# A change to a kernel

A Trainium2 kernel in raw Bass. Each change is traced through the code before it is run; then its result is given, and at the end why.

## The inputs

From the reference program:

~~~python
D_MODEL = 1024
BATCH = 1
SEQ = 512
DEPTH = 2
DEC_BATCH = 8
DEC_SEQ = 8
PAST_LEN = 2048
PAGE_SIZE = 128
N_MIXERS = 2
N_MLSTM = (DEPTH + 1) // 2
N_SWA = DEPTH // 2
MLSTM_HEADS = 4
MLSTM_DV = D_MODEL // MLSTM_HEADS
MLSTM_DK = MLSTM_DV // 2
MLSTM_CHUNK = 64
SWA_HEAD_DIM = 64
SWA_HEADS = D_MODEL // SWA_HEAD_DIM
SWA_KV_HEADS = 4
SWA_GROUP = SWA_HEADS // SWA_KV_HEADS
WINDOW = 128
ROT_DIM = SWA_HEAD_DIM // 4
ROPE_THETA = 500000.0
D_FF = 2816
CONV_W = 3
EPS = 1e-6
kernel_name = 'hybrid_mlstm_swa_convglu_step'
_drawn_inputs = setup_inputs
def setup_inputs(seed: int = 0) -> dict:
    key = jax.random.key(seed)
    ks = jax.random.split(key, 24)
    f32 = jnp.float32
    nrm = lambda k, shape, s: jax.random.normal(k, shape, f32) * s
    w_buf = min(WINDOW, PAST_LEN)
    mlstm_in_width = 2 * MLSTM_HEADS * MLSTM_DK + 2 * MLSTM_HEADS * MLSTM_DV + 2 * MLSTM_HEADS
    swa_in_width = (SWA_HEADS + 2 * SWA_KV_HEADS) * SWA_HEAD_DIM
    b_gates = jnp.concatenate([
        nrm(ks[0], (N_MLSTM, MLSTM_HEADS), 0.1),
        3.0 + nrm(ks[1], (N_MLSTM, MLSTM_HEADS), 0.1)], axis=-1)
    return {
        'x_prompt': nrm(ks[2], (BATCH, SEQ, D_MODEL), 1.0),
        'x_sample': nrm(ks[3], (DEC_BATCH, DEC_SEQ, D_MODEL), 1.0),
        'state_mlstm_C': nrm(ks[4], (N_MLSTM, DEC_BATCH, MLSTM_HEADS, MLSTM_DK, MLSTM_DV), 0.1),
        'state_mlstm_n': nrm(ks[5], (N_MLSTM, DEC_BATCH, MLSTM_HEADS, MLSTM_DK), 0.5),
        'state_mlstm_m': nrm(ks[6], (N_MLSTM, DEC_BATCH, MLSTM_HEADS), 1.0),
        'cache_swa_k': nrm(ks[7], (N_SWA, DEC_BATCH, w_buf, SWA_KV_HEADS, SWA_HEAD_DIM), 1.0),
        'cache_swa_v': nrm(ks[8], (N_SWA, DEC_BATCH, w_buf, SWA_KV_HEADS, SWA_HEAD_DIM), 1.0),
        'state_ffn_conv': nrm(ks[9], (DEPTH, DEC_BATCH, CONV_W - 1, D_FF), 1.0),
        'norm_mix': 1.0 + nrm(ks[10], (DEPTH, D_MODEL), 0.02),
        'norm_ffn': 1.0 + nrm(ks[11], (DEPTH, D_MODEL), 0.02),
        'w_mlstm_in': nrm(ks[12], (N_MLSTM, D_MODEL, mlstm_in_width), D_MODEL ** -0.5),
        'b_mlstm_gates': b_gates,
        'mlstm_head_norm': 1.0 + nrm(ks[13], (N_MLSTM, MLSTM_HEADS * MLSTM_DV), 0.02),
        'w_mlstm_out': nrm(ks[14], (N_MLSTM, MLSTM_HEADS * MLSTM_DV, D_MODEL), (MLSTM_HEADS * MLSTM_DV) ** -0.5),
        'w_swa_qkv': nrm(ks[15], (N_SWA, D_MODEL, swa_in_width), D_MODEL ** -0.5),
        'swa_q_norm': 1.0 + nrm(ks[16], (N_SWA, SWA_HEAD_DIM), 0.02),
        'swa_k_norm': 1.0 + nrm(ks[17], (N_SWA, SWA_HEAD_DIM), 0.02),
        'swa_sinks': nrm(ks[18], (N_SWA, SWA_HEADS), 0.5),
        'w_swa_out': nrm(ks[19], (N_SWA, SWA_HEADS * SWA_HEAD_DIM, D_MODEL), (SWA_HEADS * SWA_HEAD_DIM) ** -0.5),
        'w_ffn_up': nrm(ks[20], (DEPTH, D_MODEL, 2 * D_FF), D_MODEL ** -0.5),
        'ffn_conv_w': nrm(ks[21], (DEPTH, CONV_W, D_FF), CONV_W ** -0.5),
        'ffn_conv_b': nrm(ks[22], (DEPTH, D_FF), 0.02),
        'w_ffn_down': nrm(ks[23], (DEPTH, D_FF, D_MODEL), D_FF ** -0.5),
    }
def setup_inputs(seed=0):
    import zlib
    import numpy as np
    out = dict(_drawn_inputs(seed))
    spreads = {}
    factors = {'mlstm_head_norm': 4.544,
     'swa_q_norm': 8.0,
     'swa_k_norm': 2.834,
     'swa_sinks': 64.0,
     'ffn_conv_b': 4.068}
    for name, (base, spread) in spreads.items():
        noise = np.random.default_rng([zlib.crc32(name.encode()), seed]).standard_normal(out[name].shape)
        drawn = base * np.exp(spread * noise) if base else spread * noise
        out[name] = __import__('jax').numpy.asarray(drawn.astype(out[name].dtype))
    for name, factor in factors.items():
        out[name] = (out[name] * factor).astype(out[name].dtype)
    return out
~~~

## The kernel

This version passes the check below. Parts that the changes do not touch are left out, as marked.

~~~python
import concourse.bass as bass
from concourse import mybir
from contextlib import ExitStack
D = 1024
SEQ = 512
NB, TB = 8, 8
NS = NB * TB
T = SEQ + NS
HALF = T // 2
KD = D // 128
FF = 2816
KF = FF // 128
TT = 5
ROWS = [128, 128, 128, 128, NS]
# ... lines 15 to 19 left out
WSCALE = 64.0
NEG = -1.0e30
KEYS = WIN + NS
RING = 4
# ... lines 24 to 27 left out
SEGS = [("qk", 8), ("v", 8), ("o", 8), ("mout", 8), ("up0", 44), ("down0", 32),
        ("qkv", 12), ("sout", 8), ("up1", 44), ("down1", 32)]
SEG0 = {}
_n = 0
for _name, _count in SEGS:
    SEG0[_name] = _n
    _n += _count
UNITS = _n
DOWN_K = [6, 6, 5, 5]
CONST = [("ident", 128), ("ones", 128), ("eps", 1), ("sel", 4 * 128), ("cmask", 128), ("bmask", NS), ("blk", NB),
# ... lines 38 to 49 left out
def build(nc, I, O):
# ... lines 51 to 53 left out
    with ctx:
# ... lines 55 to 57 left out
        def sem(name):
            return ctx.enter_context(nc.semaphore(name))
        C = sb("C", [128, NKEPT])
        ident16 = sb("ident16", [128, 128], bf16)
        xT = sb("xT", [128, KD, T])
# ... lines 63 to 65 left out
        wH = sb("wH", [128, RING, 1024], f16)
        wL = sb("wL", [128, RING, 1024], f16)
        pff = sb("pff", [128, KF, 40])
        pd = sb("pd", [128, KD, 5])
        convO = sb("convO", [128, 2, NCO, KF])
# ... lines 71 to 76 left out
        ident, ones, eps = const("ident"), const("ones"), const("eps")
# ... lines 78 to 137 left out
        both = ExitStack()
# ... lines 139 to 167 left out
        hH = sb("hH", [128, KF, T], f16, into=ph)
        hL = sb("hL", [128, KF, T], f16, into=ph)
# ... lines 170 to 172 left out
        crow = sb("crow", [NCO * KF // 4, 2, 512], into=ph)
        ytok = sb("ytok", [128, TT, D], into=ph)
        ph.close()
        both.close()
        PS = ctx.enter_context(nc.psum_tensor("PS", [128, 8, 512], f32))
        def pair(p):
            return PS[:, 2 * p:2 * p + 2, 0:HALF]
        def halves(ap):
            return ap.rearrange("p (a b) -> p a b", a=2)
        dI, dC, dMask = sem("dI"), sem("dC"), sem("dMask")
        dX = [sem(f"dX{tt}") for tt in range(TT)]
        dRows, dGate, dMisc = sem("dRows"), sem("dGate"), sem("dMisc")
        staged = [sem(f"staged{i}") for i in range(RING)]
        hi_ready, lo_ready, unit_used = sem("hi_ready"), sem("lo_ready"), sem("unit_used")
        x_tr = sem("x_tr")
        par_tr, par_in = sem("par_tr"), sem("par_in")
        masks_in = sem("masks_in")
        out_done, y_out = sem("out_done"), sem("y_out")
        chA, chV = sem("act_chain"), sem("dve_chain")
# ... lines 192 to 197 left out
        nrm = {s: sem("norm_" + s) for s in ("ps", "rs", "tmp", "hi", "lo")}
        free = {s: sem(s + "_free") for s in ("qk", "v", "o", "qkv")}
        tile_done = {s: sem(s + "_tile_done") for s in ("v", "qkv")}
        gsem = {s: sem("gate_" + s) for s in ("w_hi", "w_lo", "ps", "in", "softplus", "scans", "rows", "tr", "cols", "m_out", "kt", "kw", "kts", "exps", "parts")}
        hsem = {s: sem("head_" + s) for s in ("r", "d", "s", "ss", "es", "ws", "nraw", "nq", "q", "e", "w", "kwm", "u", "c", "num", "cs", "csi",
                                              "sq", "z", "f", "t", "g", "hi", "lo", "pad", "ntr", "nin", "so")}
        dC0 = [sem("dC0a"), sem("dC0b")]
        c_out = [sem("c_outa"), sem("c_outb")]
        asem = {s: sem("attn_" + s) for s in ("sq", "rss", "rs", "rope", "tr", "trA", "trV", "s", "m", "e", "p", "t",
                                              "pt", "o", "os", "ob", "oh", "ol", "cz", "kz")}
        dKV = sem("dKV")
        ff = [{s: sem(f"ffn{i}_{s}") for s in ("hist", "gate", "tail", "acc", "half", "conv", "u",
# ... lines 210 to 215 stand in the diff
        pads = sem("pads")
        block = ctx.enter_context(nc.Block())
        def unit(name, i, u):
            n0 = SEG0[name]
            return n0 + 4 * i + u, u % RING, n0 // RING + i + u // RING
        def ahead(n):
            return n[0] + RING, n[1], n[2] + 1
        def split_act(act, n):
            num, slot, turn = n
            act.wait_ge(staged[slot], (turn + 1) * 16)
            if not (isinstance(num, int) and num < RING):
                act.wait_ge(unit_used, num - (RING - 1))
            nc.scalar.activation(wH[:, slot, :], stage[:, slot, :], ACT.Copy, scale=WSCALE).then_inc(hi_ready, 1)
        def split_dve(dve, n):
            num, slot, turn = n
            dve.wait_ge(hi_ready, num + 1)
            nc.vector.scalar_tensor_tensor(out=wL[:, slot, :], in0=stage[:, slot, :], scalar=WSCALE,
                                           in1=wH[:, slot, :], op0=ALU.mult,
                                           op1=ALU.subtract).then_inc(lo_ready, 1)
        THREE = [(0, 0), (0, 1), (1, 0)]
# ... lines 236 to 241 left out
        def hidden(b, k):
            return (hH, hL)[b][:, k, :]
        def fm_unit(pe, n, ks, xs, out, first, last, k_wait=None, done=True, at=0):
            num, slot, _ = n
            pe.wait_ge(lo_ready, num + 1)
            w = (wH, wL)
            for j, k in enumerate(ks):
                if k_wait is not None:
                    k_wait(k)
                for a, b in THREE:
                    for hf in range(2):
                        m = nc.tensor.matmul(out[:, hf, :], w[a][:, slot, 128 * (at + j):128 * (at + j + 1)],
                                             xs(b, k)[:, HALF * hf:HALF * (hf + 1)],
                                             start=(first and j == 0 and (a, b) == THREE[0]),
                                             stop=(last and j == len(ks) - 1 and (a, b) == THREE[2]))
            if done:
                m.then_inc(unit_used, 1)
        def pe_fm_seg(pe, name, ready, bank_wait=None, xs=normed):
            with pe.Fori(0, 2) as i:
                for u in range(4):
                    if bank_wait is not None:
                        bank_wait(u)
                    pe.wait_ge(free[name] if name in free else res[name][0], 4 * i + u + 1)
                    fm_unit(pe, unit(name, i, u), range(KD), xs, pair(u), True, True,
# ... lines 266 to 270 left out
        def tm_product(tt, x, w, first, last):
            for out, cols in tm_parts(tt):
                m = nc.tensor.matmul(out, x, w[:, cols], start=first, stop=last, skip_group_check=True)
            return m
        def tm_done(eng, name, c, tt):
            if tt < TT - 1:
                eng.wait_ge(tile_done[name], (TT - 1) * c + tt + 1)
            else:
                eng.wait_ge(unit_used, SEG0[name] + 4 * c + 4)
        SX = {"mout": 4, "sout": 4, "down0": 2, "down1": 2}
        def pe_norm(pe, i, name):
            pe.wait_ge(res[name][1], 2 + KD)
            for hf in range(2):
                m = nc.tensor.matmul(PS[:, 6 + hf, 0:HALF], ones, sqsum[:, HALF * hf:HALF * (hf + 1)],
                                     start=True, stop=True)
            m.then_inc(nrm["ps"], 1)
        def act_rstd(act, i):
            act.preload_act_table_set("natural_log_exp_and_others")
            act.wait_ge(nrm["ps"], i + 1)
            link("A", act, nc.scalar.activation(halves(rstd[:, :]), pair(3), ACT.Ln, bias=eps, scale=1.0 / D))
            nc.scalar.activation(rstd[:, :], rstd[:, :], ACT.Exp, scale=-0.5).then_inc(nrm["rs"], 1)
        def act_norm(act, i):
            act_rstd(act, i)
            for k in range(KD):
                act.wait_ge(nrm["tmp"], KD * i + k + 1)
                nc.scalar.activation(hnH[:, k, :], ntmp[:, k % 2, :], ACT.Copy).then_inc(nrm["hi"], 1)
        def dve_norm(dve, i, row):
# ... lines 298 to 302 left out
            for k in range(KD):
                if k >= 2:
                    dve.wait_ge(nrm["lo"], KD * i + k - 1)
                nc.vector.scalar_tensor_tensor(out=ntmp[:, k % 2, :], in0=xT[:, k, :], scalar=pd[:, k, row:row + 1],
# ... lines 307 to 311 left out
        def residual(dve, name, m, p):
            nc.vector.scalar_tensor_tensor(out=halves(xT[:, m, :]), in0=pair(p), scalar=1.0 / WSCALE,
                                           in1=halves(xT[:, m, :]), op0=ALU.mult, op1=ALU.add).then_inc(res[name][0], 1)
        def act_tile(act, name, i, row, m, buf):
            act.wait_ge(res[name][0], m + 1 + SX[name])
            nc.scalar.activation(zH[:, m, :], xT[:, m, :], ACT.Copy, scale=pd[:, m, row:row + 1]).then_inc(nrm["hi"], 1)
            act.wait_ge(res[name][1], m + 1)
            nc.scalar.activation(ntmp[:, buf, :], xT[:, m, :], ACT.Square).then_inc(nrm["tmp"], 1)
        def dve_tile(dve, name, i, row, m, buf):
            dve.wait_ge(nrm["hi"], m + KD * i + 1)
            nc.vector.scalar_tensor_tensor(out=zL[:, m, :], in0=xT[:, m, :], scalar=pd[:, m, row:row + 1],
                                           in1=zH[:, m, :], op0=ALU.mult, op1=ALU.subtract).then_inc(nrm["lo"], 1)
            dve.wait_ge(nrm["tmp"], m + KD * i + 1)
            dve.wait_ge(res[name][1], m + 2)
            nc.vector.tensor_tensor(sqsum[:, :], sqsum[:, :], ntmp[:, buf, :], ALU.add).then_inc(res[name][1], 1)
        def dve_fm_res(dve, name, i, row, pairs=(0, 1, 2, 3)):
            link("V", dve, nc.vector.memset(sqsum[:, :], 0.0))
            with dve.Fori(0, 2) as it:
                for u in range(4):
                    n = unit(name, it, u)
                    dve.wait_ge(unit_used, n[0] + 1)
                    residual(dve, name, 4 * it + u, pairs[u])
# ... lines 334 to 344 left out
        CONV_ROWS = NCO * KF // 4
        def pe_ffn(pe, L):
            up, down, f = f"up{L}", f"down{L}", ff[L]
            def up_two(i, first=False):
                for s in range(2):
                    pe.wait_ge(f["gate"], 2 * i + s + 1)
                    fm_unit(pe, unit(up, i, 2 * s), range(KD), scaled_x, pair(2 * s), True, True,
# ... lines 352 to 358 left out
                    fm_unit(pe, unit(up, i, 2 * s + 1), range(KD), scaled_x, pair(2 * s + 1), True, True)
            from_ = ("mout", "sout")[L]
            pe.wait_ge(res[from_][0], SX[from_] + 5)
            up_two(0, True)
            with pe.Fori(1, KF // 2) as i:
                up_two(i)
            pe.wait_ge(f["u"], 2 + KF - 1)
            def two(i, name=down):
                for s in range(2):
                    pe.wait_ge(res[name][0], 2 * i + s + 1)
                    k0 = 0
                    for u in range(4):
                        n = SEG0[name] + 8 * i + 4 * s + u, u, None
                        fm_unit(pe, n, range(k0, k0 + DOWN_K[u]), hidden, pair(s), u == 0, u == 3,
                                k_wait=(lambda k: pe.wait_ge(f["hL"], k + 3)) if s == 0 else None)
                        k0 += DOWN_K[u]
            if L == 0:
                with pe.Fori(0, 3) as i:
                    two(i)
                two(3)
                return
            pe.wait_ge(f["tail"], KF)
            pe.wait_ge(f["gate"], 2 + KF)
            for lay in range(2):
                rows = convO[:, lay, :, :].rearrange("p c t -> p (c t)")
                for g in range(4):
                    m = nc.tensor.transpose(PS[0:CONV_ROWS, 4 + lay, 128 * g:128 * (g + 1)],
# ... lines 386 to 392 stand in the diff
                    fm_unit(pe, (SEG0[down] + 4 * m + u, u, None), range(k0, k0 + DOWN_K[u]), hidden, pair(m % 2),
                            u == 0, u == 3, k_wait=(lambda k: pe.wait_ge(f["hL"], k + 3)) if m == 0 else None)
                    k0 += DOWN_K[u]
                if m:
# ... lines 397 to 420 stand in the diff
            with act.Fori(0, KF // 2) as i:
                for s in range(2):
                    t = 2 * i + s
                    ng, nu = unit(up, i, 2 * s), unit(up, i, 2 * s + 1)
                    act.wait_ge(f["gate"], t + 3)
                    nc.scalar.activation(acc[:, s, 0:CC], G[:, s, 2:GC], ACT.Identity, bias=pff[:, t, 38 + L:39 + L],
                                         scale=pff[:, t, 32 + 3 * L + 2:33 + 3 * L + 2]).then_inc(f["acc"], 1)
                    split_act(act, ahead(ng))
                    act.wait_ge(f["conv"], t + 3)
                    nc.scalar.activation(acc[:, s, 0:CC], acc[:, s, 0:CC], ACT.Gelu).then_inc(f["gelu"], 1)
                    split_act(act, ahead(nu))
                    act.wait_ge(f["h32"], t + 3)
                    nc.scalar.activation(hH[:, t, :], h32[:, s, :], ACT.Copy).then_inc(f["hH"], 1)
            def down_two(i):
                for s in range(2):
                    for u in range(4):
                        v = 4 * s + u
                        split_act(act, (SEG0[down] + 8 * i + v + RING, u, (SEG0[down] + v) // 4 + 2 * i + 1))
                    act_tile(act, down, 2, 1, 2 * i + s, s)
            if L == 0:
                for i in range(4):
                    down_two(i)
                return
            act.wait_ge(ctr, 1)
            for lay in range(2):
                nc.scalar.activation(crow[:, lay, :], PS[0:CONV_ROWS, 4 + lay, :], ACT.Copy).then_inc(cin, 1)
            for m in range(KD):
                for u in range(4):
                    if m < KD - 1:
# ... lines 450 to 456 stand in the diff
                return a.rearrange("p (b c) -> p b c", c=TB)
            def rows(a):
                return a.rearrange("p (b c) -> p b c", c=2 + TB)
            dve.wait_ge(nrm["rs"], 2 * L + 2)
            with dve.Fori(0, KF // 2) as i:
                for s in range(2):
                    t = 2 * i + s
                    ng, nu = unit(up, i, 2 * s), unit(up, i, 2 * s + 1)
                    dve.wait_ge(f["hist"], t + 1)
                    dve.wait_ge(unit_used, ng[0] + 1)
                    ps = pair(2 * s)
                    for out, a, b in ((G[:, s, 2:2 + HALF], ps[:, 0, :], rstd[:, 0:HALF]),
                                      (G[:, s, 2 + HALF:2 + SEQ], ps[:, 1, 0:SEQ - HALF], rstd[:, HALF:SEQ]),
                                      (rows(G[:, s, 2 + SEQ:GC])[:, :, 2:2 + TB], blocks(ps[:, 1, SEQ - HALF:HALF]),
                                       blocks(rstd[:, SEQ:T]))):
                        last = nc.vector.scalar_tensor_tensor(out=out, in0=a, scalar=1.0 / WSCALE, in1=b,
# ... lines 473 to 475 left out
                    nc.vector.scalar_tensor_tensor(
                        out=acc[:, s, 0:CC], in0=G[:, s, 0:CC], scalar=pff[:, t, 32 + 3 * L:33 + 3 * L],
                        in1=acc[:, s, 0:CC], op0=ALU.mult, op1=ALU.add).then_inc(f["half"], 1)
                    dve.wait_ge(f["half"], t + 1)
                    nc.vector.scalar_tensor_tensor(
                        out=acc[:, s, 0:CC], in0=G[:, s, 1:1 + CC], scalar=pff[:, t, 33 + 3 * L:34 + 3 * L],
                        in1=acc[:, s, 0:CC], op0=ALU.mult, op1=ALU.add).then_inc(f["conv"], 1)
                    split_dve(dve, ahead(ng))
                    dve.wait_ge(unit_used, nu[0] + 1)
                    dve.wait_ge(f["hL"], t + 1)
                    nc.vector.scalar_tensor_tensor(out=halves(h32[:, s, :]), in0=pair(2 * s + 1), scalar=1.0 / WSCALE,
# ... lines 487 to 497 left out
            def two(i):
                for s in range(2):
                    for u in range(4):
                        v = 4 * s + u
                        split_dve(dve, (SEG0[down] + 8 * i + v + RING, u, None))
                    dve.wait_ge(unit_used, SEG0[down] + 8 * i + 4 * s + 4)
                    residual(dve, down, 2 * i + s, s)
                    dve_tile(dve, down, 2, 1, 2 * i + s, s)
            if L == 0:
                with dve.Fori(0, 3) as i:
                    two(i)
                two(3)
                return
            for m in range(KD):
# ... lines 512 to 522 stand in the diff
            pool.wait_ge(pads, L + 1)
            with pool.Fori(0, KF // 2) as i:
                for s in range(2):
                    t = 2 * i + s
                    pool.wait_ge(f["conv"], t + 1)
                    nc.gpsimd.tensor_copy(
                        G[:, s, 2 + SEQ:GC].rearrange("p (b c) -> p b c", c=2 + TB)[:, :, 0:2],
                        pff[:, t, 16 * L:16 * L + 16].rearrange("p (b c) -> p b c", c=2)).then_inc(f["hist"], 1)
                    pool.wait_ge(f["gate"], t + 3)
                    nc.gpsimd.tensor_copy(convO[:, L, 0:2, t], G[:, s, SEQ:SEQ + 2])
                    nc.gpsimd.tensor_copy(
# ... lines 534 to 551 left out
        def group_evac(act, g):
# ... lines 553 to 555 left out
            if kind == "cache":
                J, b = divmod(4 * args, NB)
                m = nc.scalar.activation(KcT[:, J, b:b + 4, :], ps, ACT.Copy)
            elif kind == "q":
                c, tt = args
                if tt < 4:
                    m = nc.scalar.activation(qTT[:, c, :, 128 * tt:128 * (tt + 1)], ps, ACT.Copy, scale=qwT[:, 0:1])
                else:
                    m = nc.scalar.activation(qS[:, c, :, :].rearrange("p b (g t) -> p g b t", t=TB),
                                             ps[:, :, 0:NS].rearrange("p g (b t) -> p g b t", t=TB), ACT.Copy,
                                             scale=qwT[:, 0:1])
            else:
                m = nc.scalar.activation(kTT[:, :, 128 * args:128 * args + ROWS[args]], ps[:, 0:2, 0:ROWS[args]],
                                         ACT.Copy)
# ... lines 570 to 573 left out
        def qkv_part(c, tt, part):
            src, cols = tm_parts(tt)[part]
            c0 = 512 * QKV[c]
            if c == 0:
                return src, qtok[0:ROWS[tt], tt, c0 + cols.start:c0 + cols.stop], cols
            dst = qtok[0:ROWS[tt], tt, c0:c0 + 512].rearrange("p (g a d) -> p a g d", a=2, d=HD)
            if tt < TT - 1:
                return src.rearrange("p (a g d) -> p a g d", a=2, d=HD), dst, cols
            return src.rearrange("p (g d) -> p g d", d=HD), dst[:, part], cols
# ... lines 583 to 595 left out
        def _(pe):
            def square_sums(tt):
# ... lines 598 to 601 left out
                lo, hi = 128 * tt, 128 * tt + ROWS[tt]
                for a, b in ((lo, min(hi, HALF)), (max(lo, HALF), hi)):
                    if a >= b:
                        continue
                    for k in range(KD):
                        m = nc.tensor.matmul(PS[:, 6 + a // HALF, a % HALF:a % HALF + b - a], ones, sq8[:, k, a:b],
# ... lines 608 to 610 left out
            for tt in range(TT):
# ... lines 612 to 614 left out
                r = ROWS[tt]
                for k in range(KD):
                    m = nc.tensor.transpose(PS[:, 2 * (tt % 3) + k // 4, 128 * (k % 4):128 * (k % 4) + r],
                                            xtok[0:r, tt, 128 * k:128 * (k + 1)], ident[0:r, 0:r])
# ... lines 619 to 623 left out
            for k in range(KD):
                nc.tensor.transpose(PS[:, 4, 5 * k:5 * (k + 1)], rowsD[:, 128 * k:128 * (k + 1)], ident[0:5, 0:5])
            for k in range(KF):
                m = nc.tensor.transpose(PS[:, 2 + k // 12, 40 * (k % 12):40 * (k % 12) + 40],
                                        rowsF[:, 128 * k:128 * (k + 1)], ident[0:40, 0:40])
# ... lines 629 to 631 left out
            for k in range(KD):
                pe.wait_ge(nrm["lo"], k + 1)
                for a, b in THREE:
                    for hf in range(2):
                        m = nc.tensor.matmul(PS[0:64, 6 + hf, 0:HALF], (gwH, gwL)[a][:, k, :],
                                             (hnH, hnL)[b][:, k, HALF * hf:HALF * (hf + 1)],
                                             start=(k == 0 and (a, b) == THREE[0]),
                                             stop=(k == KD - 1 and (a, b) == THREE[2]))
# ... lines 640 to 643 left out
            def gate_columns():
# ... lines 645 to 647 left out
                for tt in range(TT):
                    r = ROWS[tt]
                    for j, row in enumerate((LI, WS)):
                        nc.tensor.transpose(PS[0:r, 5, 8 * tt + 4 * j:8 * tt + 4 * j + 4],
                                            row[:, 128 * tt:128 * tt + r], ident[0:4, 0:4])
                    nc.tensor.transpose(PS[:, 5, 40 + 4 * ((tt + 1) % TT):44 + 4 * ((tt + 1) % TT)],
                                        E1[:, 128 * tt:128 * (tt + 1)], ident[0:4, 0:4])
                nc.tensor.transpose(PS[:, 5, 64:96], n0r[:, :], ident[0:32, 0:32]).then_inc(gsem["tr"], 1)
                pe.wait_ge(free["qk"], 4 + 8)
            def keys_turn(tt):
                if tt >= 2:
                    pe.wait_ge(gsem["kw"], tt - 1)
                r = ROWS[tt]
                for h in range(MH):
                    m = nc.tensor.transpose(PS[0:r, 6 + tt % 2, 128 * h:128 * (h + 1)],
                                            kT[:, h, 128 * tt:128 * tt + r], ident)
                m.then_inc(gsem["kt"], 1)
            for c in range(2):
                if c:
                    gate_columns()
                for u in range(4):
# ... lines 669 to 671 left out
                    pe.wait_ge(lo_ready, num + 1)
                    for tt in range(TT):
                        if u == 0:
                            pe.wait_ge(free["v"], TT * c + tt + 1)
                        rows = ROWS[tt]
                        for kk in range(2):
                            for a, b in THREE:
                                m = tm_product(tt, (hnH, hnL)[b][:, 2 * u + kk, 128 * tt:128 * tt + rows],
                                               (wH, wL)[a][:, slot, 512 * kk:512 * (kk + 1)],
                                               u == 0 and kk == 0 and (a, b) == THREE[0],
                                               u == 3 and kk == 1 and (a, b) == THREE[2])
                        if tt == TT - 1:
                            m.then_inc(unit_used, 1)
# ... lines 685 to 687 left out
            def gate_tile(t):
# ... lines 689 to 694 left out
                fm_unit(pe, unit("o", t // 4, t % 4), range(KD), normed, pair(2), True, True)
# ... lines 696 to 784 left out
            def head_turn(h):
# ... lines 786 to 790 left out
                for e in range(2):
                    for tt in range(4):
                        nc.tensor.transpose(PS[:, long[e], 128 * tt:128 * (tt + 1)],
                                            ftok[:, tt, 128 * e:128 * (e + 1)], ident)
                    m = nc.tensor.transpose(PS[:, short, 128 * e:128 * (e + 1)], ftok[:, 4, 128 * e:128 * (e + 1)], ident)
# ... lines 796 to 810 left out
            def mout_part(u, ks, k_wait=None):
                fm_unit(pe, unit("mout", 0, u), ks, gated, pair(MOUT_PAIR[u]), ks[0] == 0, ks[-1] == KD - 1,
# ... lines 813 to 815 left out
            pe.wait_ge(res["mout"][0], 2)
# ... lines 817 to 819 left out
            nc.tensor.transpose(PS[0:36, 2, 0:DK], nnew[:, :], ident).then_inc(hsem["ntr"], 1)
# ... lines 821 to 825 left out
            pe.wait_ge(res["mout"][0], 4)
            for u in (2, 3):
                mout_part(u, range(KD))
            for u in range(4):
                pe.wait_ge(res["mout"][0], 4 + u + 1)
                fm_unit(pe, unit("mout", 1, u), range(KD), gated, pair(MOUT_PAIR[u]), True, True)
            pe_ffn(pe, 0)
            def column_sums():
                pe.wait_ge(res["down0"][1], 2 + KD)
                for tt in range(TT):
                    m = nc.tensor.matmul(PS[0:ROWS[tt], 5, tt:tt + 1], sqsum[:, 128 * tt:128 * tt + ROWS[tt]], ones[:, 0:1],
                                         start=True, stop=True)
                m.then_inc(nrm["ps"], 1)
            def group(g):
# ... lines 840 to 844 left out
                if kind == "cache":
                    for q in range(4):
                        J, b = divmod(4 * args + q, NB)
                        m = nc.tensor.transpose(PS[:, group_bank(g), 128 * q:128 * (q + 1)],
                                                Kc[:, b, 128 * J:128 * (J + 1)], ident)
                elif kind == "q":
                    c, tt = args
                    pe.wait_ge(asem["rope"], c + 2)
                    r = ROWS[tt]
                    for q in range(4):
                        m = nc.tensor.transpose(
                            PS[:, group_bank(g), 128 * q:128 * q + r],
                            qtok[0:r, tt, 512 * c + 128 * q:512 * c + 128 * (q + 1)],
                            ident[0:r, 0:r])
                else:
                    tt = args
                    pe.wait_ge(asem["rope"], 1)
                    r = ROWS[tt]
                    for J in range(2):
                        m = nc.tensor.transpose(PS[:, group_bank(g), 128 * J:128 * J + r],
                                                qtok[0:r, tt, 1024 + 128 * J:1024 + 128 * (J + 1)],
                                                ident[0:r, 0:r])
                m.then_inc(asem["tr"], 1)
            for c in range(3):
                for u in range(4):
# ... lines 870 to 873 left out
                    pe.wait_ge(lo_ready, num + 1)
                    for tt in range(TT):
                        if u == 0:
                            pe.wait_ge(free["qkv"], TT * c + tt + 1)
                        if c == 0 and u == 0:
                            pe.wait_ge(res["down0"][0], SX["down0"] + (7 if tt < 2 else 8))
                        rows = ROWS[tt]
                        for kk in range(2):
                            if c == 0 and tt == 0:
                                pe.wait_ge(nrm["lo"], KD * 2 + 2 * u + kk + 1)
                            for a, b in THREE:
                                m = tm_product(tt, (zH, zL)[b][:, 2 * u + kk, 128 * tt:128 * tt + rows],
                                               (wH, wL)[a][:, slot, 512 * kk:512 * (kk + 1)],
                                               u == 0 and kk == 0 and (a, b) == THREE[0],
                                               u == 3 and kk == 1 and (a, b) == THREE[2])
                        if tt == TT - 1:
                            m.then_inc(unit_used, 1)
# ... lines 891 to 1015 left out
            for t in range(2, 8):
                pe.wait_ge(res["sout"][0], t + 1)
# ... lines 1018 to 1020 left out
        def _(act):
# ... lines 1022 to 1036 left out
            nc.scalar.activation(gwH[:, :, :], gwS[:, :, :], ACT.Copy, scale=WSCALE).then_inc(gsem["w_hi"], 1)
# ... lines 1038 to 1042 left out
            nc.scalar.activation(halves(LI[:, :]), PS[0:4, 6:8, 0:HALF], ACT.Identity, bias=gb[:, 0:1],
                                 scale=1.0 / WSCALE).then_inc(gsem["in"], 1)
            nc.scalar.activation(halves(FG[:, :]), PS[32:36, 6:8, 0:HALF], ACT.Identity, bias=gb[:, 1:2],
                                 scale=1.0 / WSCALE).then_inc(gsem["in"], 1)
# ... lines 1047 to 1050 left out
            for i, scale in enumerate((1.0 / WSCALE, DK ** -0.5 / WSCALE)):
                for u in range(4):
                    n = unit("qk", i, u)
                    act.wait_ge(unit_used, n[0] + 1)
# ... lines 1055 to 1065 left out
            act.wait_ge(gsem["cols"], 1)
# ... lines 1067 to 1074 left out
            nc.scalar.activation(kts[:, :], PS[0:NS, 6, :], ACT.Copy).then_inc(gsem["kts"], 1)
# ... lines 1076 to 1091 left out
            def head_high(h):
                for e in range(2):
                    act.wait_ge(hsem["g"], 2 * h + e + 1)
                    nc.scalar.activation(gated(0, 2 * h + e), hs[:, e, :], ACT.Copy).then_inc(hsem["hi"], 1)
# ... lines 1096 to 1127 left out
            nc.scalar.activation(nrow[:, :], PS[0:36, 2, 0:DK], ACT.Copy).then_inc(hsem["nin"], 1)
# ... lines 1129 to 1132 left out
            def column_rstd():
# ... lines 1134 to 1140 left out
                nc.scalar.activation(short, short, ACT.Copy, scale=1.0 / WSCALE).then_inc(nrm["rs"], 1)
# ... lines 1142 to 1149 left out
            for c in range(3):
# ... lines 1151 to 1165 left out
                for tt in range(TT):
                    tm_done(act, "qkv", c, tt)
                    r = ROWS[tt]
                    for part in range(len(tm_parts(tt))):
                        src, dst, cols = qkv_part(c, tt, part)
# ... lines 1171 to 1193 left out
            def out_high(x):
# ... lines 1195 to 1199 left out
                src, cols = out_of(x)
                nc.scalar.activation(cols(hnH), src, ACT.Copy).then_inc(asem["oh"], 1)
# ... lines 1202 to 1206 left out
            for x in range(NI):
# ... lines 1208 to 1215 left out
                if n == 0:
                    nc.scalar.activation(PT[:, x % 2, 1, :], PS[:, 5, :], ACT.Copy).then_inc(asem["pt"], 1)
                else:
                    nc.scalar.activation(PT[:, x % 2, :, :], PS[:, 4:6, :], ACT.Copy).then_inc(asem["pt"], 1)
# ... lines 1220 to 1230 left out
        def _(dve):
            dve.sem_inc(free["v"], TT)
            for s in ("mout", "sout"):
                dve.sem_inc(res[s][0], 4)
                dve.sem_inc(res[s][1], 2)
            for L in range(2):
                dve.sem_inc(res[f"down{L}"][0], 2)
                dve.sem_inc(res[f"down{L}"][1], 2)
# ... lines 1239 to 1244 left out
            for tt in (1, 3):
                dve.wait_ge(x_tr, tt + 1)
                cols = slice(128 * tt, 128 * tt + 128)
# ... lines 1248 to 1250 left out
                nc.vector.tensor_tensor(sq8[:, :, cols], xT[:, :, cols], xT[:, :, cols], ALU.mult).then_inc(xqV, 1)
# ... lines 1252 to 1259 left out
            nc.vector.tensor_copy(pff[:, 12:KF, :].rearrange("p k r -> p (k r)"), PS[:, 3, 0:400]).then_inc(par_in, 1)
# ... lines 1261 to 1268 left out
            link("V", dve, nc.vector.tensor_tensor_scan(GB[:, :], scanm[:, 0:T], GL[:, :], 0.0,
                                                        ALU.mult, ALU.add))
# ... lines 1271 to 1278 left out
            link("V", dve, nc.vector.tensor_tensor_scan(GM[:, :], scanm[:, T:2 * T], GA2[:, :], 0.0,
                                                        ALU.add, ALU.max))
            nc.vector.tensor_tensor(GB[:, :], GB[:, :], GM[:, :], ALU.add)
# ... lines 1282 to 1310 left out
            for c in range(2):
                if c:
# ... lines 1313 to 1316 left out
                    nc.vector.tensor_copy(n0T[:, :], PS[:, 5, 64:96]).then_inc(gsem["cols"], 1)
                    dve.wait_ge(gsem["cols"], 1)
# ... lines 1319 to 1329 left out
                for tt in range(TT):
                    tm_done(dve, "v", c, tt)
                    dst = vM[0:ROWS[tt], tt, 2 * c:2 * c + 2, 0:DV]
                    if tt < TT - 1:
                        m = nc.vector.tensor_scalar(dst, PS[:, tt, :].rearrange("p (h e) -> p h e", h=2),
                                                    1.0 / WSCALE, None, ALU.mult)
                    else:
                        for j, (part, _) in enumerate(tm_parts(tt)):
                            m = nc.vector.tensor_scalar(dst[:, j, :], part, 1.0 / WSCALE, None, ALU.mult)
# ... lines 1339 to 1382 left out
            def head_states(h):
# ... lines 1384 to 1387 left out
                for i in range(4):
                    dve.wait_ge(hsem["u"], 4 * h + i + 1)
                    if i == 0:
                        nc.vector.tensor_copy(Cst[:, hb, 0, :], PS[:, 6, 0:DV + 1]).then_inc(hsem["c"], 1)
                        continue
                    dve.wait_ge(hsem["c"], 4 * h + i)
                    nc.vector.scalar_tensor_tensor(out=Cst[:, hb, i, :], in0=Cst[:, hb, i - 1, :],
                                                   scalar=dec[:, hb, i - 1:i], in1=PS[:, 6 + i % 2, 0:DV + 1],
                                                   op0=ALU.mult, op1=ALU.add).then_inc(hsem["c"], 1)
            def gate_input(t):
                dve.wait_ge(unit_used, SEG0["o"] + t + 1)
                nc.vector.tensor_scalar(halves(so[:, t % 4, :]), pair(2), -1.0 / WSCALE, 88.0, ALU.mult,
# ... lines 1400 to 1410 left out
            def head_stats(h):
                dve.wait_ge(hsem["sq"], h + 1)
                nc.vector.scalar_tensor_tensor(out=stat[:, 2, :], in0=stat[:, 0, :], scalar=1.0 / DV,
                                               in1=stat[:, 1, :], op0=ALU.mult, op1=ALU.add).then_inc(hsem["z"], 1)
            def head_new_memories(h, rnd):
                hb = h % 2
                dve.wait_ge(hsem["cs"], 2 * h + rnd + 1)
                if rnd == 0:
# ... lines 1419 to 1421 left out
                    nc.vector.tensor_tensor(nnew[:, 4:36].rearrange("p (b h) -> p b h", h=MH)[:, :, h], nmul[:, :],
                                            nraw[:, NB * h:NB * (h + 1)], ALU.add)
                for i in range(2):
                    for g in range(2):
                        b = 4 * g + 2 * rnd + i
                        m = nc.vector.scalar_tensor_tensor(
                            out=C0[:, hb, b, :], in0=C0[:, hb, b, :], scalar=dec[:, hb, 3 + b:4 + b],
                            in1=PS[:, 6 + g, 256 * i:256 * (i + 1)], op0=ALU.mult, op1=ALU.add)
# ... lines 1430 to 1476 left out
            def norm_rope(c):
# ... lines 1478 to 1486 left out
                for tt in range(TT):
                    s = sqx(tt)[0:ROWS[tt], 0:64 * nh]
# ... lines 1489 to 1492 left out
                    m = nc_.tensor_reduce(out[0:ROWS[tt], tt], s, AX.X, ALU.add)
# ... lines 1494 to 1509 left out
                for q, (u, v) in enumerate(((lo, cs), (hi, sn), (hi, cs), (lo, sn))):
# ... lines 1511 to 1513 left out
                m = nc_.tensor_tensor(hi, turned[2], turned[3], ALU.add)
# ... lines 1515 to 1522 left out
            for c in range(3):
# ... lines 1524 to 1530 left out
                if c == 2:
                    for tt in range(TT):
                        dve.wait_ge(asem["sq"], tt + 1)
                        for part in range(len(tm_parts(tt))):
                            src, dst, _ = qkv_part(c, tt, part)
                            m = nc.vector.tensor_scalar(dst, src, rcol[0:ROWS[tt], tt:tt + 1], None, ALU.mult)
# ... lines 1537 to 1541 left out
            def maxima(x):
# ... lines 1543 to 1559 left out
                nc.vector.tensor_tensor(four(s[:, 3, :]), sink, four(s[:, 2, :]), ALU.add).then_inc(asem["m"], 1)
            def normalise(x):
# ... lines 1562 to 1564 left out
                link("V", dve, nc.vector.tensor_tensor(s[:, 4, :], s[:, 4, :], s[:, 5, :], ALU.add))
# ... lines 1566 to 1579 left out
            def out_low(x):
                dve.wait_ge(asem["oh"], x + 1)
                src, cols = out_of(x)
                nc.vector.tensor_tensor(cols(hnL), src, cols(hnH), ALU.subtract).then_inc(asem["ol"], 1)
# ... lines 1584 to 1603 left out
        def _(sp):
            def load(n, src, cols=1024):
                num, slot, _turn = n
                if not (isinstance(num, int) and num < RING):
                    sp.wait_ge(lo_ready, num - (RING - 1))
                sp.dma_start(stage[:, slot, 0:cols].rearrange("p (k c) -> p k c", k=src.shape[1]), src) \
# ... lines 1610 to 1613 left out
            def fm(name, w, c0, first=0):
# ... lines 1615 to 1617 left out
                if first < 2:
                    with sp.Fori(first, 2) as i:
                        for u in range(4):
                            load(unit(name, i, u), w[:, :, bass.ds(i * 512 + (c0 + 128 * u), 128)])
            def tm(name, w, c0, chunks):
                with sp.Fori(0, chunks) as c:
                    for u in range(4):
                        load(unit(name, c, u), w[:, 2 * u:2 * u + 2, bass.ds(c * 512 + c0, 512)])
            def ffn(L):
                up, down = k_major(I["w_ffn_up"][L]), k_major(I["w_ffn_down"][L])
                with sp.Fori(0, KF // 2) as i:
                    for u in range(4):
                        load(unit(f"up{L}", i, u), up[:, :, bass.ds(i * 256 + (FF * (u % 2) + 128 * (u // 2)), 128)])
                with sp.Fori(0, KD) as m:
                    k0 = 0
                    for u in range(4):
                        load(unit(f"down{L}", m, u), down[:, k0:k0 + DOWN_K[u], bass.ds(m * 128, 128)],
                             128 * DOWN_K[u])
                        k0 += DOWN_K[u]
            sp.dma_start(C[:, 0:NFIRST], I["const"][:, 0:NFIRST]).then_inc(dI, 16)
            for tt in range(4):
                sp.dma_start(xtok[:, tt, :], I["x_prompt"][0, 128 * tt:128 * (tt + 1), :]).then_inc(dX[tt], 16)
            sp.dma_start(xtok[0:NS, 4, :], I["x_sample"].rearrange("b t d -> (b t) d")).then_inc(dX[4], 16)
            for rows, src in ((rowsD[0:2, :], I["norm_mix"]), (rowsD[2:4, :], I["norm_ffn"]),
# ... lines 1642 to 1645 left out
                sp.dma_start(rows, src).then_inc(dRows, 16)
            fm("qk", win, 0, first=1)
            tm("v", win, 2 * MH * DK, 2)
            fm("o", win, 2 * MH * DK + MH * DV)
            fm("mout", k_major(I["w_mlstm_out"][0]), 0)
            ffn(0)
            for u in range(4):
                load(unit("qkv", 0, u), wqkv[:, 2 * u:2 * u + 2, 1024:1536])
            for c in (1, 2):
                for u in range(4):
                    load(unit("qkv", c, u), wqkv[:, 2 * u:2 * u + 2, 512 * (c - 1):512 * c])
# ... lines 1657 to 1670 stand in the diff
                pool.dma_start(dst, src).then_inc(s, 16)
            outs = [0]
            def store(dst, src, s=None):
                if s is None:
                    s = out_done
                    outs[0] += 1
                pool.dma_start(dst, src).then_inc(s, 16)
            nc.gpsimd.memset(gwS[:, :, :], 0.0).then_inc(gsem["w_hi"], 1)
            pool.wait_ge(gsem["w_hi"], 1)
            win = I["w_mlstm_in"][0].rearrange("(k p) c -> p k c", p=128)
# ... lines 1681 to 1690 left out
            pool.wait_ge(lo_ready, 2)
# ... lines 1692 to 1694 left out
            for name in ("k", "v"):
                store(O["sample_" + name][0, :, 0:WIN - TB], I["cache_swa_" + name][0, :, TB:WIN])
            pool.wait_ge(gsem["rows"], 1)
            store(O["prompt_m"].rearrange("a b h -> h (a b)"), GB[:, SEQ - 1:SEQ], gsem["m_out"])
            store(O["sample_m"][0].rearrange("b h -> h b"),
                  GB[:, SEQ:T].rearrange("p (b t) -> p b t", t=TB)[:, :, TB - 1], gsem["m_out"])
            for h in range(MH):
                pool.wait_ge(hsem["csi"], 2 * h + 2)
                store(O["sample_C"][0, :, h].rearrange("b d e -> d b e"), C0[:, h % 2, :, :], c_out[h % 2])
                store(O["prompt_C"][0, 0, h], Cst[:, h % 2, 3, 0:DV], c_out[h % 2])
# ... lines 1705 to 1708 left out
            store(O["prompt_n"][0, 0], nrow[0:4, :])
            store(O["sample_n"][0].rearrange("b h d -> (b h) d"), nrow[4:36, :])
# ... lines 1711 to 1716 left out
            pool.wait_ge(unit_used, SEG0["qkv"])
# ... lines 1718 to 1734 left out
            for name, c in (("k", 1024), ("v", 1280)):
                store(O["prompt_" + name][0, 0].rearrange("t h d -> t (h d)"), qtok[:, 3, c:c + 256])
                for b in range(NB):
                    store(O["sample_" + name][0, b, WIN - TB:WIN].rearrange("t h d -> t (h d)"),
# ... lines 1739 to 1743 left out
            for L in range(2):
                prompt = O["prompt_conv"][L, 0].rearrange("r (t c) -> (r t) c", c=128)
                sample = O["sample_conv"][L].rearrange("b r (t c) -> (b r t) c", c=128)
                for g in range(4):
                    lo, hi = CONV_ROWS * g, CONV_ROWS * (g + 1)
                    if g == 0:
                        store(prompt, crow[0:2 * KF, L, 0:128])
                        lo = 2 * KF
                    store(sample[lo - 2 * KF:hi - 2 * KF, :], crow[lo - CONV_ROWS * g:CONV_ROWS, L, 128 * g:128 * (g + 1)])
            pool.wait_ge(out_done, 16 * outs[0])
def constants():
# ... lines 1755 to 1759 left out
    put("ident", np.eye(128))
# ... lines 1761 to 1769 left out
    for tt in range(4):
# ... lines 1771 to 1795 left out
_OUTS = [("y_prompt", (1, SEQ, D)), ("y_sample", (NB, TB, D)),
# ... lines 1797 to 1800 left out
def kernel(**inputs):
# ... lines 1802 to 1808 left out
    I = {n: nc.dram_tensor("in_" + n, a.shape, f32, kind="ExternalInput").ap() for n, a in arrays.items()}
    O = {n: nc.dram_tensor("out_" + n, shape, f32, kind="ExternalOutput").ap() for n, shape in _OUTS}
    build(nc, I, O)
    r = run_bass_kernel_spmd(nc, [{"in_" + n: a for n, a in arrays.items()}], core_ids=[0])
    return tuple(r.results[0]["out_" + n] for n, _ in _OUTS)
~~~

## The check

Each version is built for the chip and then run in the instruction-level simulator with its race detector on. The run must end, and the outputs must be finite and agree with the reference within bounds. A version can fail by a data race, a semaphore race, a deadlock, NaN or inf, wrong values, a read of memory that it has not written, or a refusal by the build. The simulator fills memory that was never written with NaN and refuses most reads of bytes that still belong to an earlier tile.

## Change 1, to the kernel above

~~~diff
--- before.py
+++ after.py
@@ -210,6 +210,7 @@
                                                "gelu", "h32", "hH", "hL")} for i in range(2)]
         res = {s: (sem(s + "_res_x"), sem(s + "_res_sq")) for s in ("mout", "sout", "down0", "down1")}
         ctr, cin = sem("conv_out_tr"), sem("conv_out_in")
+        last_half = sem("last_half")
         ytr, yA, yV = sem("y_tr"), sem("y_in_act"), sem("y_in_dve")
         xV = sem("x_in_dve")
         xqA, xqV = sem("x_sq_act"), sem("x_sq_dve")
@@ -386,7 +387,7 @@
                                             rows[:, CONV_ROWS * g:CONV_ROWS * (g + 1)], ident)
             m.then_inc(ctr, 1)
             pe.wait_ge(f["u"], 2 + KF)
-            for m in range(KD):
+            for m in range(KD - 1):
                 pe.wait_ge(res[down][0], m + 1)
                 k0 = 0
                 for u in range(4):
@@ -397,24 +398,46 @@
                     if m == 1:
                         pe.wait_ge(cin, 2)
                     stripe(pe, m - 1)
-            stripe(pe, KD - 1)
-        def stripe(pe, m):
-            pe.wait_ge(res["down1"][0], m + 1 + SX["down1"])
-            if m >= 2:
+            pe.wait_ge(res[down][0], KD)
+            for hf in range(2):
+                k0 = 0
+                for u in range(4):
+                    pe.wait_ge(lo_ready, SEG0[down] + 4 * (KD - 1) + u + 1)
+                    for j, k in enumerate(range(k0, k0 + DOWN_K[u])):
+                        for a, b in THREE:
+                            m = nc.tensor.matmul(pair(1)[:, hf, :], (wH, wL)[a][:, u, 128 * j:128 * (j + 1)],
+                                                 hidden(b, k)[:, HALF * hf:HALF * (hf + 1)],
+                                                 start=(k == 0 and (a, b) == THREE[0]),
+                                                 stop=(k == KF - 1 and (a, b) == THREE[2]))
+                    k0 += DOWN_K[u]
+                m.then_inc(last_half, 1)
+                if hf == 0:
+                    stripe(pe, KD - 2)
+            stripe(pe, KD - 1, (0, 1))
+            stripe(pe, KD - 1, (2, 3, 4))
+        def stripe_bank(m, second):
+            return 4 + 2 * ((m + (1 if second else 0)) % 2)
+        def stripe(pe, m, tiles=range(TT)):
+            pe.wait_ge(res["down1"][0], m + 1 + SX["down1"] + (tiles[0] > 0))
+            if m >= 2 and tiles[0] == 0:
                 pe.wait_ge(yA, m - 1)
                 pe.wait_ge(yV, m - 1)
-            b = 4 + 2 * (m % 2)
-            for tt in range(4):
-                t = nc.tensor.transpose(PS[:, b, 128 * tt:128 * (tt + 1)], xT[:, m, 128 * tt:128 * (tt + 1)], ident)
-            t = nc.tensor.transpose(PS[0:NS, b + 1, 0:128], xT[:, m, SEQ:T], ident)
+            b = stripe_bank(m, tiles[0] > 0)
+            if tiles[0] > 0:
+                pe.wait_ge(yA, m)
+                pe.wait_ge(yV, m)
+            for tt in tiles:
+                out = PS[:, b, 128 * tt:128 * (tt + 1)] if tt < 4 else PS[0:NS, b + 1, 0:128]
+                t = nc.tensor.transpose(out, xT[:, m, 128 * tt:128 * tt + ROWS[tt]], ident)
             t.then_inc(ytr, 1)
-        def act_stripe(act, m):
-            act.wait_ge(ytr, m + 1)
-            nc.scalar.activation(ytok[:, 0:4, 128 * m:128 * (m + 1)],
-                                 PS[:, 4 + 2 * (m % 2), :].rearrange("p (a t) -> p a t", a=4), ACT.Copy).then_inc(yA, 1)
-        def dve_stripe(dve, m):
-            dve.wait_ge(ytr, m + 1)
-            nc.vector.tensor_copy(ytok[0:NS, 4, 128 * m:128 * (m + 1)], PS[0:NS, 5 + 2 * (m % 2), 0:128]).then_inc(yV, 1)
+        def act_stripe(act, m, a=0, b=4, n=0):
+            act.wait_ge(ytr, m + 1 + n)
+            nc.scalar.activation(ytok[:, a:b, 128 * m:128 * (m + 1)],
+                                 PS[:, stripe_bank(m, n), 128 * a:128 * b].rearrange("p (a t) -> p a t", t=128),
+                                 ACT.Copy).then_inc(yA, 1)
+        def dve_stripe(dve, m, n=0):
+            dve.wait_ge(ytr, m + 1 + n)
+            nc.vector.tensor_copy(ytok[0:NS, 4, 128 * m:128 * (m + 1)], PS[0:NS, 1 + stripe_bank(m, n), 0:128]).then_inc(yV, 1)
         def act_ffn(act, L):
             up, down, f = f"up{L}", f"down{L}", ff[L]
             act.preload_act_table(ACT.Gelu)
@@ -450,7 +473,8 @@
                         split_act(act, (SEG0[down] + 4 * m + u + RING, u, SEG0[down] // 4 + m + 1))
                 if m:
                     act_stripe(act, m - 1)
-            act_stripe(act, KD - 1)
+            act_stripe(act, KD - 1, 0, 2)
+            act_stripe(act, KD - 1, 2, 4, 1)
         def dve_ffn(dve, L):
             up, down, f = f"up{L}", f"down{L}", ff[L]
             def blocks(a):
@@ -512,11 +536,21 @@
                 for u in range(4):
                     if m < KD - 1:
                         split_dve(dve, (SEG0[down] + 4 * m + u + RING, u, None))
-                dve.wait_ge(unit_used, SEG0[down] + 4 * m + 4)
-                residual(dve, down, m, m % 2)
+                if m < KD - 1:
+                    dve.wait_ge(unit_used, SEG0[down] + 4 * m + 4)
+                    residual(dve, down, m, m % 2)
+                else:
+                    for hf in range(2):
+                        dve.wait_ge(last_half, hf + 1)
+                        x = xT[:, m, HALF * hf:HALF * (hf + 1)]
+                        nc.vector.scalar_tensor_tensor(out=x, in0=pair(1)[:, hf, :], scalar=1.0 / WSCALE, in1=x,
+                                                       op0=ALU.mult, op1=ALU.add).then_inc(res[down][0], 1)
+                        if hf == 0:
+                            dve_stripe(dve, m - 1)
+                    continue
                 if m:
                     dve_stripe(dve, m - 1)
-            dve_stripe(dve, KD - 1)
+            dve_stripe(dve, KD - 1, 1)
         def pool_ffn(pool, L):
             f = ff[L]
             nc.gpsimd.memset(G[:, :, 0:2], 0.0).then_inc(pads, 1)
@@ -1657,14 +1691,15 @@
             fm("sout", k_major(I["w_swa_out"][0]), 0)
             ffn(1)
             for m in range(8):
-                sp.wait_ge(yA, m + 1)
                 cols = slice(128 * m, 128 * (m + 1))
-                sp.dma_start(O["y_prompt"][0].rearrange("(a p) d -> p a d", p=128)[:, :, cols],
-                             ytok[:, 0:4, cols]).then_inc(y_out, 16)
+                for i, (a, b) in enumerate(((0, 4),) if m < 7 else ((0, 2), (2, 4))):
+                    sp.wait_ge(yA, m + 1 + i)
+                    sp.dma_start(O["y_prompt"][0].rearrange("(a p) d -> p a d", p=128)[:, a:b, cols],
+                                 ytok[:, a:b, cols]).then_inc(y_out, 16)
                 sp.wait_ge(yV, m + 1)
                 sp.dma_start(O["y_sample"].rearrange("b t d -> (b t) d")[:, cols],
                              ytok[0:NS, 4, cols]).then_inc(y_out, 16)
-            sp.wait_ge(y_out, 16 * 16)
+            sp.wait_ge(y_out, 16 * 17)
         @block.gpsimd
         def _(pool):
             def load(dst, src, s):
~~~

### Trace

**1. Hunks in order.**
- New semaphore `last_half`.
- `pe_ffn`, L=1: the `m` loop shrinks to 0..6. Row tile 7 is written out by halves into `pair(1)` (banks 2 and 3), incrementing `last_half`. Stripe 6 goes between the halves, and stripe 7 is split into tiles (0,1) and (2,3,4).
- `stripe`, `stripe_bank`, `act_stripe`, `dve_stripe`: banks 4..7, `ytr`, `yA`, `yV`, `ytok`.
- `act_ffn`: stripe 7 in two pieces.
- `dve_ffn`: the residual of tile 7 in two halves, with `res["down1"][0]` incremented twice.
- SP: 17 output DMAs instead of 16.

**2. `last_half`.** Only PE increments it and only DVE waits on it. One more name keeps the printed list below the 256 on the core, of which some are reserved.

**3. Main loop, starting values.** DVE gives `dve.sem_inc(res[f"down{L}"][0], 2)`, so residual r brings the counter to r+3. PE at m=0 waits for 1, at m=3 for 4 (residual 1, which last read pair 1), and at m=6 for 7 (residual 4, pair 0). Stripes 0..5 are issued at m=1..6. The `cin` wait stays at m=1, before stripe 0 first touches banks 4 and 5.

**4. Tile 7, bank reuse.** Pair 1 was last written at m=5. `pe.wait_ge(res[down][0], KD)` needs 8, which is residual 5. DVE has then finished reading banks 2 and 3. Residual 6 may still be reading banks 0 and 1, which the new matmuls do not touch.

**5. Tile 7, weights and flags.** Slot is `u`. Every count in `SEGS` is a multiple of 4, so unit SEG0+28+u sits in slot u. The wait `lo_ready` ≥ SEG0+28+u+1 equals the `num + 1` of `fm_unit`. `DOWN_K` sums to 22, so k runs 0..21. `start` falls on k=0 with pair (0,0), and `stop` on k=21 with (1,0), once per half. Half 0 lies in bank 2 and half 1 in bank 3, each 288 fp32 wide. The Trainium skill's PSUM page says `first_mm` clears bits over its own bank only, so half 1's start cannot disturb bank 2. The moving slice is 288 columns, as before. Does the ring overwrite slots before half 1 reads them again? `split_act` and `split_dve` are guarded by `if m < KD - 1`, so units 28..31 are the last writers.

**6. Removed `unit_used` increments.** Four increments vanish. Printed waiters: the ACT split at m=6 asks for num−3, at most SEG0+28, which m=6 supplies with its fourth unit. DVE asks for SEG0+4m+4 only for m ≤ 6. Pool asks for SEG0["qkv"], long before. No printed wait needs the missing four.

**7. Hidden operands.** `k_wait` on `f["hL"]` exists only at m=0 and covers all 22 k there. Tile 7 follows on the same queue, so its hH and hL reads are covered.

**8. DVE, half 0.** It waits `last_half` ≥ 1, incremented by the last half-0 matmul. The skill states that matmuls complete in program order, so bank 2 is finished. DVE reads bank 2 while PE writes bank 3 or banks 4/5: different banks. The operands are one PSUM input and one SBUF input, [128,288] each, with output equal to the SBUF input element for element. The counter goes 9→10. Then `dve_stripe(6)` waits `ytr` ≥ 7 and reads bank 5; `yV` becomes 7. Half 1 waits `last_half` ≥ 2 and the counter becomes 11. `continue` skips the old stripe call, which was already made inside, so stripe 6 is done once.

**9. Stripe 6 on PE.** `tiles` is `range(5)` and `tiles[0]` is 0. It waits 6+1+2 = 9 (residual 6), `yA` ≥ 5 and `yV` ≥ 5 (stripe 4, the former owner of banks 4 and 5). Bank is 4+2·(6%2) = 4. `ytr` becomes 7.

**10. Stripe 7, first piece.** It waits 10, so columns 0:288 of `xT[:, 7]` are final, and tiles 0 and 1 read only 0:256. DVE's half 1 may concurrently write 288:576: no shared byte. `yA`, `yV` ≥ 6 free bank 6 from stripe 5. It writes `PS[:, 6, 0:256]`; `ytr` becomes 8.

**11. Stripe 7, second piece.** Tile 2 spans 256:384 and straddles 288; is half 1 awaited? `m + 1 + SX["down1"] + (tiles[0] > 0)` is 11, met only after half 1. The bank is 4+2·(8%2) = 4, with the small tile in bank 5. Those banks belonged to stripe 6, whose readers increment `yA` and `yV` to 7; the added waits are `yA` ≥ 7 and `yV` ≥ 7. Both queues are strict FIFO, so count 7 cannot come from stripe 7 alone. ACT may still be reading bank 6, which is not written now. `ytr` becomes 9.

**12. ACT and DVE evacuation.** ACT's loop makes stripes 0..6. Then `act_stripe(7, 0, 2)` waits 8 and reads bank 6, columns 0:256, as two tiles of 128, matching `ytok[:, 0:2]`; `yA` 8. The next waits 9 and reads bank 4, columns 256:512, just written as tiles 2 and 3; `yA` 9. DVE's `dve_stripe(7, 1)` waits 9 and reads bank 1+4 = 5; `yV` 8. ACT on bank 4 and DVE on bank 5 do not collide. Default arguments give the old addresses for stripes 0..6.

**13. Could the engines lock?** PE half 0 needs DVE's splits at m=6, which precede residual 6 and need only ACT splits freed by PE's m=6 units. Stripe 6 needs residual 6, which needs those same finished units. DVE's stripe 6 needs PE's stripe 6, issued before half 1. PE's second piece needs half 1's residual, which needs only `last_half` = 2 and DVE's stripe 6. The order is acyclic.

**14. SP.** For m=7 the waits are `yA` ≥ 8 for `ytok[:, 0:2]` and ≥ 9 for `ytok[:, 2:4]`, then `yV` ≥ 8. DMAs total 7·2+3 = 17, matching `16 * 17`. The destinations are disjoint and the source and destination shapes agree: [128,2,128].

**15. Weighing.** No fault survived. The riskiest new access is the reuse of banks 4 and 5 by stripe 7's second piece straight after stripe 6; `pe.wait_ge(yA, m)` with `pe.wait_ge(yV, m)` closes it. The straddling tile 2 is closed by the extra one in the `res` wait. Left-out lines could hold another `unit_used` waiter, though none is printed. The forecast is a pass.

Verdict before the run: it passes the check (chance of passing: 93 in 100).

### Result

The version passed the check. It also gave the right result on a Trainium2 chip.

## Why change 1 passed

A near version failed with a data race:

~~~text
PsumBankConflict: PSUM bank conflict (core 0): PE WRITE(PS) and the earlier Activation READ(PS) both use PSUM bank 6, partitions 0-31, and nothing orders them: the earlier instruction is Activation instruction #736 and engine PE is only synchronized with Activation instructions through #734.
Prior Instruction I-7409 : ACT Activation wait:S[y_tr]>=8 out=[dt.float32@ytok_set+896:[[5120, 128], [1024, 2], [1, 128]]] in=[dt.float32@PS_set+3072:[[4096, 128], [1, 256]], 0, 1, 0] func=ActivationFunctionType.Copy  update:S[y_in_act]++1
[cut]
~~~

From that version to this one:

~~~diff
--- before.py
+++ after.py
@@ -416,4 +416,6 @@
             stripe(pe, KD - 1, (0, 1))
             stripe(pe, KD - 1, (2, 3, 4))
+        def stripe_bank(m, second):
+            return 4 + 2 * ((m + (1 if second else 0)) % 2)
         def stripe(pe, m, tiles=range(TT)):
             pe.wait_ge(res["down1"][0], m + 1 + SX["down1"] + (tiles[0] > 0))
@@ -421,5 +423,8 @@
                 pe.wait_ge(yA, m - 1)
                 pe.wait_ge(yV, m - 1)
-            b = 4 + 2 * (m % 2)
+            b = stripe_bank(m, tiles[0] > 0)
+            if tiles[0] > 0:
+                pe.wait_ge(yA, m)
+                pe.wait_ge(yV, m)
             for tt in tiles:
                 out = PS[:, b, 128 * tt:128 * (tt + 1)] if tt < 4 else PS[0:NS, b + 1, 0:128]
@@ -429,9 +434,9 @@
             act.wait_ge(ytr, m + 1 + n)
             nc.scalar.activation(ytok[:, a:b, 128 * m:128 * (m + 1)],
-                                 PS[:, 4 + 2 * (m % 2), 128 * a:128 * b].rearrange("p (a t) -> p a t", t=128),
+                                 PS[:, stripe_bank(m, n), 128 * a:128 * b].rearrange("p (a t) -> p a t", t=128),
                                  ACT.Copy).then_inc(yA, 1)
         def dve_stripe(dve, m, n=0):
             dve.wait_ge(ytr, m + 1 + n)
-            nc.vector.tensor_copy(ytok[0:NS, 4, 128 * m:128 * (m + 1)], PS[0:NS, 5 + 2 * (m % 2), 0:128]).then_inc(yV, 1)
+            nc.vector.tensor_copy(ytok[0:NS, 4, 128 * m:128 * (m + 1)], PS[0:NS, 1 + stripe_bank(m, n), 0:128]).then_inc(yV, 1)
         def act_ffn(act, L):
             up, down, f = f"up{L}", f"down{L}", ff[L]
~~~

The rule comes from a skill page and from the message: TensorE must not write a PSUM bank × quadrant while ScalarE reads it, even in other columns.

The place most easily broken is the split of stripe 7. Its first piece goes to bank 6, and ACT copies tiles 0 and 1 out of it at `ytr` 8. Meanwhile PE is free to transpose tiles 2, 3 and 4 once `res["down1"][0]` reaches 11.

The near version wrote tiles 2 and 3 to the same bank, `b = 4 + 2 * (m % 2)` (tile 4 went to `b + 1`, bank 7), and its second piece had no wait on `yA`. The message shows exactly that reader: `wait:S[y_tr]>=8`, PS offset 3072 (bank 6), 256 columns. PE is ordered only through ACT #734, likely stripe 5's copy, awaited by the first piece's `yA` ≥ 6. The disjoint columns did not help.

Here `stripe_bank(m, tiles[0] > 0)` sends the second piece to banks 4 and 5. Their last users are stripe 6's readers, and `pe.wait_ge(yA, m)` and `pe.wait_ge(yV, m)` with m = 7 require both counts at 7, so those copies are done. `act_stripe` and `dve_stripe` take their bank from the same function, so they read where PE wrote. The new bank without those two waits is not run.

The trace in hindsight. Step 11 decided it: the second piece uses banks 4 and 5, waits for `yA` and `yV` at 7, and leaves bank 6 alone while ACT may still be reading it. Step 12 matched the readers to those banks.



Steps 6 and 15 left open a `unit_used` waiter in unprinted lines; the completed run shows that none waits for the four missing increments.

To carry over. When a transpose into one PSUM bank is split so that its evacuation can start early, check that the later piece writes a different bank, or waits for the reader of the first, since disjoint columns do not separate engines; then check that the new bank's previous readers are awaited.
